# A change to a kernel

A Trainium2 kernel in raw Bass. Each change is traced through the code before it is run; then its result is given, and at the end why.

## The inputs

From the reference program:

~~~python
D_MODEL = 1024
BATCH = 1
SEQ = 512
DEPTH = 1
CTX_LEN = 256
GRID_W = 64
CHUNK = 64
N_DIR = 2
GLA_HEADS = 4
GLA_DK = 64
GLA_DV = 128
GLA_RANK = 16
GLA_TAU = 16.0
GLA_QK = GLA_HEADS * GLA_DK
GLA_V = GLA_HEADS * GLA_DV
GDN_HEADS = 4
GDN_DK = 128
GDN_DV = 128
GDN_QK = GDN_HEADS * GDN_DK
GDN_V = GDN_HEADS * GDN_DV
CONV_K = 3
CONV_CH = 2 * GDN_QK + GDN_V
EPS = 1e-6
SPLIT_SIZES = (GLA_QK, GLA_QK, GLA_V, GLA_V, N_DIR * GLA_RANK,
               GDN_QK, GDN_QK, GDN_V, GDN_V, N_DIR * GDN_HEADS, N_DIR * GDN_HEADS,
               2 * D_MODEL)
D_IN = sum(SPLIT_SIZES)
DEPTH_2 = 2
HEAD_DIM = 64
NSA_HEADS = 4
NSA_KV_HEADS = 1
CMP_LEN = 32
CMP_STRIDE = 16
CMP_HIDDEN = 128
SEL_BLOCK = 64
SEL_TOP = 16
NSA_WINDOW = 512
MLA_HEADS = 4
MLA_Q_RANK = 256
MLA_KV_RANK = 128
MLA_NOPE = 64
MLA_ROPE = 32
MLA_V = 64
ROPE_THETA = 10000.0
SWA_HEADS = 8
SWA_KV_HEADS = 1
SWA_WINDOW = 128
REL_BUCKETS = 32
REL_MAX_DIST = 512
N_BIAS_HEADS = NSA_HEADS + SWA_HEADS
NEG = -1e30
def setup_inputs(seed=0):
    out = dict(first_inputs(seed))
    for name, value in second_inputs(seed + 1).items():
        if name != "x":
            out[name + "_2"] = value
    return out
def setup_inputs(seed=0):
    import zlib
    import numpy as np
    out = dict(_drawn_inputs(seed))
    spreads = {}
    factors = {'c_ctx': 2.693,
     'gla_ub': 5.999,
     'gla_onorm': 4.464,
     'gdn_onorm': 4.427,
     'b_gate': 4.251,
     'mla_q_norm_2': 3.016,
     'swa_sinks_2': 6.147}
    for name, (base, spread) in spreads.items():
        noise = np.random.default_rng([zlib.crc32(name.encode()), seed]).standard_normal(out[name].shape)
        drawn = base * np.exp(spread * noise) if base else spread * noise
        out[name] = __import__('jax').numpy.asarray(drawn.astype(out[name].dtype))
    for name, factor in factors.items():
        out[name] = (out[name] * factor).astype(out[name].dtype)
    return out
~~~

## The kernel

This version passes the check below. Parts that the changes do not touch are left out, as marked.

~~~python
import itertools
import numpy as np
import concourse.bass as bass
from concourse import mybir
F32 = mybir.dt.float32
ACT = mybir.ActivationFunctionType
ALU = mybir.AluOpType
AX = mybir.AxisListType
EPS = 1e-6
NEG = -1e30
AQ, AK, AV, AG, ALR, BQ, BK, BV, BG, BB, MG = 0, 256, 512, 1024, 1536, 1568, 2080, 2592, 3104, 3616, 3632
N_Q, N_KV, N_G, M_CQ, M_CKV, M_KR, S_Q, S_KV, ZC = 0, 256, 640, 652, 908, 1036, 1068, 1580, 1708
C_ID, C_SEL, C_TRI, C_ONES, C_BLK, C_LVL, C_NST, C_INC, C_EYE, C_ROPE, C_OK, C_REV, C_HEAD, C_FOLD, C_BB = 0, 128, 130, 386, 514, 642, 1410, 1538, 1666, 1730, 1858, 1859, 1987, 1991, 2023
C_N = 2039
class Count:
    def __init__(self):
        self.n, self.at, self.final = 0, {}, False
    def __call__(self, *name):
        self.n += 1
        if name:
            self.at[name] = self.n
        return 1
    def __getitem__(self, name):
        name = name if isinstance(name, tuple) else (name,)
        return self.at[name] if self.final else self.at.get(name, 0)
    def mark(self, *name):
        self.at[name] = self.n
class Dry:
    def __getattr__(self, name):
        return lambda *a, **k: self
class Lane:
    def __init__(self, eng, sem=None, count=None):
        self.go, self.sem, self.count, self.seen = eng, sem, count, {}
    def wait_ge(self, sem, value):
        if value > self.seen.get(sem, 0):
            self.seen[sem] = value
            self.go.wait_ge(sem, value)
    @property
    def do(self):
        if self.count.n:
            self.wait_ge(self.sem, self.count.n)
        return self.go
class Banks:
    def __init__(self, whole):
        self.whole, self.banks = whole, [whole[:, 512 * i:512 * i + 512] for i in range(8)]
        self.k, self.ring, self.of, self.before, self.emptied = 0, list(range(8)), {}, {}, {}
    def begin(self):
        self.k, self.ring, self.now = 0, list(range(8)), {}
    def take(self, t, *name, bank=None):
        b = bank
        if b is None:
            b = self.ring[self.k % len(self.ring)]
            self.k += 1
        self.wait_empty(t, b, name)
        self.of[name] = b
        return self.banks[b]
    def wait_empty(self, t, b, name):
        if b in self.now:
            for sem, value in self.emptied.get(self.now[b], ()):
                t.wait_ge(sem, value)
        self.now[b] = name
    def take_two(self, t, *name, bank):
        for b in (bank, bank + 1):
            self.wait_empty(t, b, name)
        self.of[name] = bank
        return self.two(*name)
    def two(self, *name):
        b = self.of.get(name, 0)
        return self.whole[:, 512 * b:512 * b + 1024]
    def __getitem__(self, name):
        return self.banks[self.of.get(name, 0)]
    def empty(self, sem, count, *name):
        self.emptied[name] = self.emptied.get(name, ()) + ((sem, count.n),)
def program(nc, I, out):
    nc_allow = nc.allow_non_contiguous_dma(reason="small strided loads")
    nc_allow.__enter__()
    sv, sa, sg, st = (nc.alloc_semaphore(f"{e}_finished") for e in ("vector", "scalar", "gpsimd", "tensor"))
    nv, na, ng, nt = Count(), Count(), Count(), Count()
    counts = {"v": (sv, nv), "a": (sa, na), "g": (sg, ng), "t": (st, nt)}
    def landing(name):
        return nc.alloc_semaphore(f"{name}_landed")
    def meet(e, where):
        e.wait_ge(sv, nv["at", where])
        e.wait_ge(sa, na["at", where])
        e.wait_ge(sg, ng["at", where])
        e.wait_ge(st, nt["at", where])
        if where == "setup":
            e.wait_ge(s_br, 48)
            e.wait_ge(s_cst2, 16)
    TOT = 53184
    AR = nc.alloc_sbuf_tensor("AR", [128, TOT], F32)
    top = [0]
    def sb(n):
        a = AR[:, top[0]:top[0] + n]
        top[0] += n
        assert top[0] <= TOT, top[0]
        return a
    ps = Banks(nc.alloc_psum_tensor("PS", [128, 4096], F32))
    def mm(t, o, l, r, s, p):
        return t.matmul(o, l, r, start=s, stop=p, skip_group_check=True)
    RS, SLOT = 3, 4096
    ring = sb(RS * SLOT)
    s_ring = [landing(f"ring{i}") for i in range(RS)]
    wl = []
    def ring_slot(k):
        return k % RS if k < 16 else (1, 0, 2)[(k - 16) % RS]
    def before(k):
        return max(i for i in range(k) if ring_slot(i) == ring_slot(k))
    def wviews(k):
        views, off = [], 0
        for src, t, n in wl[k]:
            at = ring_slot(k) * SLOT + off
# ... lines 113 to 115 left out
    def wparts(k):
        return sum(len(src) if isinstance(src, list) else 1 for src, t, n in wl[k])
    def weights(t, k):
        t.wait_ge(s_ring[ring_slot(k)], 16 * sum(wparts(i) for i in range(k + 1) if ring_slot(i) == ring_slot(k)))
        return wviews(k)
# ... lines 121 to 143 left out
    W2 = len(wl)
    for l in range(2):
        w2 = I["w_in_2"][l].rearrange("(t p) n -> p t n", p=128)
        wo2 = I["w_out_2"][l].rearrange("(t p) n -> p t n", p=128)
        def cols(*parts):
            return ([w2[:, :, c:c + n] for c, n in parts], 8, sum(n for _, n in parts))
# ... lines 150 to 227 left out
        for half, ks in ((0, (0, 2)), (1, (1, 3))):
# ... lines 229 to 240 left out
    def setup_t(t):
# ... lines 242 to 251 left out
        for i, (k, lo, hi) in enumerate(BIAS):
            p = ps.take(t, "brow", k, lo, bank=i)
            mm(t.go, p[0:13, 0:hi - lo], rt[0:33, 0:13], oh[0:33, 640 * k + lo:640 * k + hi], True, True).then_inc(st, nt("brow", k, lo))
        ps.ring = [4, 5, 6, 7]
        def mod(k):
            t.wait_ge(s_wm[k], 16)
            p = ps.take(t, "mod", k, bank=k // 2 if k % 2 else None)
# ... lines 259 to 262 left out
        def mod_turned(k):
            t.wait_ge(sv, nv["mrow", k])
            p = ps.take(t, "modT", k, bank=2 + k // 2 if k % 2 else None)
# ... lines 266 to 276 left out
        ps.ring = list(range(8))
# ... lines 278 to 296 left out
    def low_rank(t, half):
        w, = weights(t, 0)
        for lo, hi in XC:
            hx, h = (hT, "hT") if lo else (hC, "hC")
            b = 4 if lo else 5
            p = ps.banks[b] if half else ps.take(t, "alr", lo, bank=b)
# ... lines 303 to 311 left out
    def queries(t, a, t0, t1):
        w, = weights(t, 1) if t0 >= 4 else wviews(1)
        t.wait_ge(s_aq, 16)
        p = ps.banks[6 + a] if t0 else ps.take(t, "aq", a, bank=6 + a)
# ... lines 316 to 341 left out
        v.do.scalar_tensor_tensor(out=bg, in0=vc("bmod", 8, 8), scalar=1.0, in1=vc("norm_g", 0, 8), op0=ALU.add, op1=ALU.mult).then_inc(sv, nv())
# ... lines 343 to 415 left out
        for half in range(2):
# ... lines 417 to 499 left out
    def gla_t(t):
        low_rank(t, 1)
        queries(t, 0, 4, 8)
        ps.ring = list(range(7))
# ... lines 504 to 522 left out
        ps.ring = list(range(8))
# ... lines 524 to 533 left out
        def gate_tile(a, lo=0, hi=8):
            p = ps.banks[6 + a % 2] if lo else ps.take(t, "ag", a, bank=6 + a % 2)
# ... lines 536 to 553 left out
        ps.ring = list(range(8))
        nt.mark("at", "gla")
    def gla_ends_t(t, hp, i, bank=None):
        n, a0, a1 = i // 2, 4 * (i % 2), 4 + 2 * (i % 2)
        t.wait_ge(sv, nv["kd", hp, n])
        p = ps.take(t, "kn", hp, n, a0, bank=bank)
# ... lines 560 to 566 left out
    def gla_sums_t(t, hp):
# ... lines 568 to 571 left out
        p = [ps.take(t, "ds", hp, b, bank=b) for b in range(6)]
# ... lines 573 to 583 left out
    def gla_scores_t(t, hp, a, banks):
        t.wait_ge(sv, nv["q", hp])
        t.wait_ge(sv, nv["k", hp])
        if a % 2 == 0:
            ps.take_two(t, "sc", hp, a // 2, bank=banks[a // 2])
# ... lines 589 to 599 left out
    def gla_out_t(t, hp, banks):
        for a in range(4):
            t.wait_ge(sv, nv["s", hp])
            p = ps.take_two(t, "oa", hp, a, bank=banks[a]).rearrange("p (h x) -> p h x", h=2)
# ... lines 604 to 660 left out
        v.do.scalar_tensor_tensor(out=U[:, qs, :], in0=U[:, qs, :], scalar=0.0, in1=E[:, qs, :], op0=ALU.min, op1=ALU.subtract).then_inc(sv, nv())
# ... lines 662 to 751 left out
    def gla_a(a_):
# ... lines 753 to 764 left out
        a_.do.activation(beta, pv[:, :, 0:8], ACT.Tanh, bias=0.0, scale=0.5).then_inc(sa, na("beta"))
        a_.wait_ge(sv, nv["u"])
        a_.do.activation(E, U, ACT.Abs, bias=0.0, scale=1.0).then_inc(sa, na())
        a_.do.activation(E, E, ACT.Exp, bias=0.0, scale=-1.0).then_inc(sa, na())
        a_.wait_ge(sv, nv["dt"])
        a_.do.activation(u2, u, ACT.Abs, bias=0.0, scale=1.0).then_inc(sa, na())
        a_.do.activation(u2, u2, ACT.Exp, bias=0.0, scale=-1.0).then_inc(sa, na())
        a_.wait_ge(s_tabs, 32)
        a_.do.activation(tabs[:, 0:8], tabs[:, 0:8], ACT.Exp, bias=0.0, scale=1.0).then_inc(sa, na())
        a_.do.activation(E, E, ACT.Ln, bias=one_c, scale=1.0).then_inc(sa, na())
        a_.do.activation(u2, u2, ACT.Ln, bias=one_c, scale=1.0).then_inc(sa, na("softplus"))
# ... lines 776 to 789 left out
        gla_ends_a(a_, 1, 0, exp=True)
        value(5)
        gla_ends_a(a_, 1, 1, exp=True)
# ... lines 793 to 819 left out
    def gla_keys_a(a_, hp, i0=0, i1=8):
# ... lines 821 to 1059 left out
    S = [SS_[:, 512 * n:512 * n + 512].rearrange("p (h d) -> p h d", h=4) for n in range(2)]
# ... lines 1061 to 1076 left out
    ORDER = [[0, 1, 2, 3, 4, 5], [1, 0, 5, 4, 3, 2]]
# ... lines 1078 to 1134 left out
    def rounds(main, chain, dense=None, late=None):
        left = iter([(x, i) for x in DENSE for i in range(LONG[x[0]])])
        ended = []
        for k in range(7):
            now = [main(n, k, ORDER[n][k]) for n in range(2)] if k < 6 else []
            now += [chain(k - 1)] if k else []
            for step in range(12):
                for x in now:
# ... lines 1143 to 1161 left out
    def delta_t(t):
# ... lines 1163 to 1165 left out
        def decay(n, k_):
            a = ORDER[n][k_]
            p = ps.take(t, "pg", n, k_, bank=4 + n)
# ... lines 1169 to 1172 left out
        def turn(k_):
            p = ps.take(t, "aT", k_, bank=4)
# ... lines 1175 to 1179 left out
        ps.ring = [b for b in range(8) if b not in (4, 5, ps.of["gam",])]
# ... lines 1181 to 1201 left out
        ps.ring = list(range(8))
        turn(0)
        def main(n, k_, a):
            for k in range(1, 6):
# ... lines 1206 to 1208 left out
                p = ps.take_two(t, "y", n, k_, k, bank=2 * n)
# ... lines 1210 to 1219 left out
                p = ps.take_two(t, "xx", n, k_, k, bank=2 * n)
# ... lines 1221 to 1234 left out
            if n == 0:
                for half in range(2):
                    ps.take(t, "uu", half, k_, bank=half)
# ... lines 1238 to 1244 left out
            if n == 1:
                p = [ps.take(t, "ww", h2, k_, bank=2 + h2) for h2 in range(2)]
# ... lines 1247 to 1257 left out
        def chain(k_):
# ... lines 1259 to 1261 left out
            for half in range(2):
                i = 2 * k_ + half
                if i:
                    p = ps.take(t, "ws", i, bank=4)
# ... lines 1266 to 1273 left out
                if isx:
                    p = ps.take(t, "qs", i, bank=5)
# ... lines 1276 to 1284 left out
                if i < 11:
                    t.wait_ge(sv, nv["vn", i])
                    p = [ps.take(t, "sn", i, h2, bank=4 + h2) for h2 in range(2)]
# ... lines 1288 to 1298 left out
            if isx:
                for n in range(2):
                    t.wait_ge(sg, ng["aq", n, k_])
                    t.wait_ge(sv, nv["vn", 2 * k_ + 1])
                    p = ps.take(t, "o2_", n, k_, bank=5 - n)
# ... lines 1304 to 1309 left out
        def dense(what, m, i):
            b = 6 + DENSE.index((what, m)) % 2
            if i == 0:
                ps.take(t, what, m, bank=b)
            p = ps.banks[b]
# ... lines 1315 to 1346 left out
        v.do.scalar_tensor_tensor(out=nbe, in0=eg, scalar=-1.0, in1=be, op0=ALU.mult, op1=ALU.mult).then_inc(sv, nv())
# ... lines 1348 to 1466 left out
    def delta_a(a_):
        meet(a_, "conv")
        a_.wait_ge(sv, nv["gam"])
        a_.do.activation(eg, gam, ACT.Exp, bias=0.0, scale=1.0).then_inc(sa, na("eg"))
        a_.wait_ge(sv, nv["ed"])
        a_.do.activation(ed, ed, ACT.Exp, bias=0.0, scale=1.0).then_inc(sa, na("ed"))
# ... lines 1473 to 1518 left out
        def late(what, m):
            if what == "mga":
# ... lines 1521 to 1523 left out
                a_.do.activation(sgm[:, m % 2, :], ps["mga", m][:, :], ACT.Tanh, bias=vc("bgate", m), scale=0.5).then_inc(sa, na("mga", m))
# ... lines 1525 to 1733 left out
    def gate_b(a, m):
        a.wait_ge(sv, nv["gb", m])
        a.do.activation(sgb[:, m, :], sgb[:, m, :], ACT.Tanh, bias=vc("bgate", 8 + m), scale=0.5).then_inc(sa, na("mgb", m))
# ... lines 1737 to 1753 left out
    def sums_of_weights(g, ka, kb, name, i):
        (wa,), (wb,) = weights(g, ka), weights(g, kb)
        k, what = divmod(i, 3)
# ... lines 1757 to 1771 left out
            e_.do.tensor_tensor(o, x, y, op).then_inc(sem, count(*name, "S", p))
# ... lines 1773 to 1811 left out
    hT2 = Tw(4096).rearrange("p (t n) -> p t n", t=8)
# ... lines 1813 to 1849 left out
    def turned_row_a(a_, l, a):
        for i in range(2):
            a_.wait_ge(st, nt["h2", l, a, i])
            a_.do.activation(hT2[:, 4 * i:4 * i + 4, 128 * a:128 * a + 128], ps["h2", l, a, i][:, :].rearrange("p (m n) -> p m n", m=4),
# ... lines 1854 to 1946 left out
        v.do.scalar_tensor_tensor(out=xns[l][:, a, :], in0=XR[:, a, :], scalar=nsm[:, a:a + 1], in1=pre_row[l], op0=ALU.mult, op1=ALU.mult).then_inc(sv, nv("xrow", l, a))
# ... lines 1948 to 1989 left out
    SZ = MXT = AR[:, keep0 + 4096:keep0 + 8192].rearrange("p (m n) -> p m n", m=8)
# ... lines 1991 to 2008 left out
    le, lf, lg, lh = (hT2[:, 4 * (i // 2):4 * (i // 2) + 4, 256 * (i % 2):256 * (i % 2) + 256] for i in range(4))
# ... lines 2010 to 2020 left out
    def sums_for_queries(g, l, p):
        w = weights(g, W2 + 10 * l + 2 + p // 2)[0]
# ... lines 2023 to 2067 left out
    def two_s(s, l):
        w0 = W2 + 10 * l
# ... lines 2070 to 2096 left out
    def pT(t, p, w, c, m, name):
        for t8 in range(8):
            x = mm(t.go, p[0:m, :], w[:, t8, c:c + m], hT2[:, t8, :], t8 == 0, t8 == 7)
        x.then_inc(st, nt(*name))
    def pN(t, p, w, c, n, a, name):
        for t8 in range(8):
            x = mm(t.go, p[:, 0:n], hT2[:, t8, 128 * a:128 * a + 128], w[:, t8, c:c + n], t8 == 0, t8 == 7)
        x.then_inc(st, nt(*name))
    def two_t(t, l):
        w0 = W2 + 10 * l
# ... lines 2107 to 2124 left out
        for k in range(4):
            for q in range(2):
                x = mm(t.go, p[64 * q:64 * q + 64, :], wk[:, 2 * k + q, :], hT2[:, 2 * k + q, :], k == 0, k == 3)
# ... lines 2128 to 2159 left out
            nt.mark("weights", w0 + 4 + kv)
        for kv in range(2):
            t.wait_ge(sv, nv["hp", l, kv])
            p = ps.take(t, "hs", l, kv)
            mm(t.go, p[:, 0:32], HP[kv], fold, True, True).then_inc(st, nt("hs", l, kv))
        t.wait_ge(s_up2, 16 * 7 * (l + 1))
        t.wait_ge(sv, nv["ct", l, 2])
        p = ps.take(t, "qr", l)
        for a in range(4):
            for k in range(2):
                x = mm(t.go, p[:, 128 * a:128 * a + 128], cqT[:, k, 128 * a:128 * a + 128], uq_rope[:, k, :], k == 0, k == 1)
        x.then_inc(st, nt("qr", l))
        for e in range(2):
            p = ps.take(t, "qn", l, e)
            for k in range(2):
                x = mm(t.go, p[:, :], uq[:, k, 128 * e:128 * e + 128], cqT[:, k, :], k == 0, k == 1)
            x.then_inc(st, nt("qn", l, e))
        for e in range(2):
            p = ps.take(t, "kn", l, e)
            mm(t.go, p[:, :], uk[:, 128 * e:128 * e + 128], ckT, True, True).then_inc(st, nt("kn", l, e))
        for i in range(2):
            p = ps.take(t, "vm", l, i)
            for a in (2 * i, 2 * i + 1):
                x = mm(t.go, p[:, 256 * (a % 2):256 * (a % 2) + 256], ckT[:, 128 * a:128 * a + 128], uv, True, True)
            x.then_inc(st, nt("vm", l, i))
        for kv in range(2):
            t.wait_ge(sv, nv["hs", l, kv])
            p = ps.take(t, "c", l, kv)
            if kv == 0:
                x = mm(t.go, p[0:64, 0:31], wc2[:, kv, :], HS[0][:, 0:31], True, True)
            else:
                x = mm(t.go, p[:, 0:64], HS4.rearrange("p h c -> p (h c)"), wc2[:, kv, :], True, True)
            x.then_inc(st, nt("c", l, kv))
        for i in range(8):
            out_gate(t, l, 7, i)
        t.wait_ge(sv, nv["rq", l])
        p = ps.take(t, "qt", l)
        for a in range(4):
            x = t.go.transpose(p[:, 128 * a:128 * a + 128], QR[:, a].rearrange("p h n -> p (h n)"), ident)
        x.then_inc(st, nt("qt", l))
        nt.mark("at", f"qkv{l}")
        for i in range(8):
            out_gate(t, l, 6, i)
    def out_gate(t, l, m, i, bank=None):
        k = W2 + 10 * l + 7 - m // 4
        w, = weights(t, k)
        if i == 0:
            ps.take(t, "sz", l, m, bank=bank)
# ... lines 2208 to 2223 stand in the diff
            v.wait_ge(st, nt["mc", l, a])
            v.do.tensor_copy(MC[:, a, :], ps["mc", l, a][:, 0:416]).then_inc(sv, nv("mc", l, a))
            ps.empty(sv, nv, "mc", l, a)
        sums_of_tokens(v, l)
        for a in range(4):
            v.wait_ge(st, nt["vn2", l, a])
            v.do.tensor_copy(VN_[:, a, :], ps["vn", l, a][:, 0:204]).then_inc(sv, nv("vn2", l))
            ps.empty(sv, nv, "vn", l, a)
        v.wait_ge(st, nt["sk", l])
        v.wait_ge(sg, ng["q0", l])
        v.wait_ge(sa, na["sk", l])
        for r in (slice(0, 64), slice(64, 128)):
            v.do.tensor_tensor(SKb[r, :, 1:129], ps["sk", l][r, :].rearrange("p (b j) -> p b j", b=4), SKx[r, :].rearrange("p (b j) -> p b j", b=4),
                               ALU.add).then_inc(sv, nv())
        ps.empty(sv, nv, "sk", l)
        v.wait_ge(st, nt["pe", l])
        v.do.tensor_copy(peT, ps["pe", l][:, 0:32]).then_inc(sv, nv("peT", l))
        ps.empty(sv, nv, "pe", l)
        v.wait_ge(s_sk, 16 * (l + 1))
        v.do.tensor_scalar(bias_c[:, :, 128:129], sinks.unsqueeze(2), -1.0, None, ALU.mult).then_inc(sv, nv())
        rope_v(v, MC[:, :, 384:400].unsqueeze(2), MC[:, :, 400:416].unsqueeze(2), 1)
        nv.mark("rk", l)
        v.wait_ge(sa, na["mcr", l])
        v.do.tensor_scalar(sm[:, 8:12], sm[:, 8:12], 0.5, None, ALU.mult).then_inc(sv, nv())
        rsq_v(v, sm[:, 8:16], sm[:, 8:16], 1.0 / 128, "mla", l)
        for a in range(4):
            v.do.tensor_scalar(MC[:, a, 0:256], MC[:, a, 0:256], sm[:, 8 + a:9 + a], None, ALU.mult).then_inc(sv, nv())
            v.do.tensor_scalar(MC[:, a, 256:384], MC[:, a, 256:384], sm[:, 12 + a:13 + a], None, ALU.mult).then_inc(sv, nv("mcn", l))
        v.wait_ge(sa, na["gates", l])
        v.do.tensor_scalar(gt_, gt_, 0.5, 0.5, ALU.mult, ALU.add).then_inc(sv, nv())
        v.do.tensor_scalar(gt_[:, 0, 0:12:3], gt_[:, 0, 0:12:3], rowok, None, ALU.mult).then_inc(sv, nv())
        for p in range(2):
            seven_queries_v(v, l, p)
        for dst, r0 in ((KS, 0), (KW, 64)):
            for r1 in (0, 64):
                v.do.tensor_copy(dst[r1:r1 + 64, :], KSW[r0:r0 + 64, :]).then_inc(sv, nv("ksw", l))
        for k in range(3):
            g = vc("qn", 2 * l + k) if k < 2 else vc("kvn", l)
            v.wait_ge(st, nt["ct", l, k])
            v.do.tensor_scalar(cqT[:, k, :] if k < 2 else ckT, ps["ct", l, k][:, :], g, None, ALU.mult).then_inc(sv, nv("ct", l, k))
            ps.empty(sv, nv, "ct", l, k)
        for p in range(2, 4):
            seven_queries_v(v, l, p)
        for kv in range(2):
            v.wait_ge(st, nt["hp", l, kv])
            v.do.tensor_copy(HP[kv], ps["hp", l, kv][:, 0:128]).then_inc(sv, nv("hp", l, kv))
            ps.empty(sv, nv, "hp", l, kv)
        v.wait_ge(st, nt["kr", l])
# ... lines 2272 to 2295 left out
        out_gate_v(v, l, 7)
# ... lines 2297 to 2311 left out
    def two_a(a_, l):
# ... lines 2313 to 2325 left out
        a_.do.activation(gt_, VN_[:, :, 128:140], ACT.Tanh, bias=0.0, scale=0.5).then_inc(sa, na("gates", l))
        for p in range(2):
            seven_queries_a(a_, l, p)
        a_.wait_ge(sv, nv["l7", l, 1])
        for kv in range(2):
            r0 = 64 * kv
            a_.do.activation(KC2[kv][0:64, :], KVC[r0:r0 + 64, :], ACT.Copy, bias=0.0, scale=1.0).then_inc(sa, na())
            a_.do.activation(KC2[kv][64:128, 0:511], KVC[r0:r0 + 64, 1:512], ACT.Copy, bias=0.0, scale=1.0).then_inc(sa, na("kvc", l))
        for p in range(2, 4):
            seven_queries_a(a_, l, p)
        for kv in range(2):
            a_.wait_ge(st, nt["hs", l, kv])
            a_.do.activation(HS[kv][:, 0:31], ps["hs", l, kv][:, 0:31], ACT.Tanh, bias=0.0, scale=0.5).then_inc(sa, na("hs", l, kv))
        a_.wait_ge(st, nt["qr", l])
        a_.wait_ge(sv, nv["ksw", l])
        a_.do.activation(QR.rearrange("p a h n -> p (a h n)"), ps["qr", l][:, :], ACT.Copy, bias=0.0, scale=-(96 ** -0.5)).then_inc(sa, na("qr", l))
        ps.empty(sa, na, "qr", l)
        for what, dst, scale in (("qn", QM, -(96 ** -0.5)), ("kn", KM, 1.0)):
            for e in range(2):
                a_.wait_ge(st, nt[what, l, e])
                for i in range(2):
                    a_.do.activation(dst[0:64, 2 * e + i, :], ps[what, l, e][64 * i:64 * i + 64, :], ACT.Copy, bias=0.0, scale=scale).then_inc(sa, na())
                ps.empty(sa, na, what, l, e)
        for i in range(2):
            a_.wait_ge(st, nt["vm", l, i])
            a_.do.activation(VM[:, 2 * i:2 * i + 2].rearrange("p a h n -> p (a h n)"), ps["vm", l, i][:, :], ACT.Copy, bias=0.0, scale=1.0).then_inc(sa, na())
            ps.empty(sa, na, "vm", l, i)
        out_gate_a(a_, l, 7)
        na.mark("at", f"qkv{l}")
    def two_g(g, l):
        ng.mark("at", f"layer{l}")
        g.wait_ge(st, nt["h2", l, 3, 1])
        for z in (SKb[:, :, 0:1], KC, HS4, Pc, RC[0][:, :, 31:32], RC[1][:, :, 31:32]):
            g.do.memset(z, 0.0).then_inc(sg, ng("q0", l))
        sums_for_queries(g, l, 0)
        rsq_g(g, sm[:, 8:16], "mla", l)
        for p in range(1, 4):
            sums_for_queries(g, l, p)
        g.wait_ge(sv, nv["peT", l])
        g.wait_ge(sa, na["kvc", l])
        for kv in range(2):
            src = bass.AP(tensor=KC2[kv].tensor, offset=KC2[kv].offset, ap=[list(KC2[kv].ap[0]), [2, 16], [16, 31]])
            g.do.tensor_tensor(RC[kv][:, :, 0:31], src, peT[:, 16 * kv:16 * kv + 16].unsqueeze(2).to_broadcast([128, 16, 31]),
                               ALU.add).then_inc(sg, ng("rc", l, kv))
        ng.mark("at", f"qkv{l}")
        meet(g, f"qkv{l}")
    JOBS = []
    for qb in range(4):
        JOBS += [(qb, *x) for x in (("slc", 0), ("win", 0), ("swa", 0), ("slc", 1), ("win", 1), ("swa", 1),
                                    ("mla", 0), ("swa", 2), ("mla", 1), ("swa", 3))]
# ... lines 2376 to 2387 stand in the diff
            return (0, 1, 129, [1]) if qb == 0 else (qb - 1, 2, 257, [0, 129])
        return 0, qb + 1, 128 * qb + 128, [128 * b for b in range(qb + 1)]
    def bias_for(qb, kind, h, nk):
        if kind == "swa":
            return bias_c[:, h, 257 - nk:257]
        return bias_a[:, 4 if kind == "mla" else h, 512 - nk:512]
    def bias_cmp(qb, nc):
        j0 = 415 - 128 * qb
        return bias_a[:, 0:4, j0:j0 + 16 * (nc - 1) + 1:16]
    def place(kind, a):
        k = 0 if kind != "swa" else 1
        c = 128 * (GROUP[k][kind] + a)
        return k, slice(c, c + 128)
    def narrow(j):
        return keys_of(JOBS[j][0], JOBS[j][1])[1] <= 2
    def halves(j):
        return ("both",) if narrow(j) else (0, 1)
    def by_vector(j, e):
        return j % 2 == 0 if e == "both" else e == 0
    def ends(j):
# ... lines 2408 to 2415 stand in the diff
            k0, nb, nk, at = keys_of(qb, kind)
            for e in range(2):
                r = slice(64 * e, 64 * e + 64)
                p = ps.take(t, "s", l, j, e, bank=next(rings[0]))
                if kind == "mla":
                    a_, b_ = QM[0:96, 2 * a + e, q], KM[0:96, 2 * a + e, 0:nk]
                elif kind == "swa":
                    c = 129 * k0 + at[0] if qb == 0 else 129 * k0 + 1
                    c = c - 1 if qb == 0 else c
                    a_, b_ = SQ[r, a, q], SK[r, c:c + nk]
                else:
                    a_, b_ = qT[r, a, q], (KS if kind == "slc" else KW)[r, 0:nk]
                mm(t.go, p[:, 0:nk], a_, b_, True, True).then_inc(st, nt("s", l, j, e))
        def score_cmp(qb):
            p = ps.take(t, "scc", l, qb, bank=next(rings[0]))
            for a in range(2):
                x = mm(t.go, p[:, 64 * a:64 * a + 64], qT[:, a, 128 * qb:128 * qb + 128], KC, True, True)
            x.then_inc(st, nt("scc", l, qb))
        def turn(j):
            qb, kind, a = JOBS[j]
            k0, nb, nk, at = keys_of(qb, kind)
            for e in range(2):
                t.wait_ge(sg, ng["normed", l, j, e])
                if e == 0 or not narrow(j):
                    p = ps.take(t, "pT", l, j, "both" if narrow(j) else e, bank=next(rings[1]))
                c = 256 * e if narrow(j) else 0
                for b in range(nb):
                    x = t.go.transpose(p[:, c + 128 * b:c + 128 * b + 128], PB[j % NJP][e][:, at[b]:at[b] + 128], ident)
                if e in halves(j):
                    x.then_inc(st, nt("pT", l, j, e))
            if narrow(j):
                x.then_inc(st, nt("pT", l, j, "both"))
        def turn_cmp(qb):
            t.wait_ge(sg, ng["pc", l, qb])
            p = ps.take(t, "pcT", l, qb, bank=next(rings[0] if qb else rings[1]))
            t.go.transpose(p[:, 0:128], Pc.rearrange("p h c -> p (h c)"), ident).then_inc(st, nt("pcT", l, qb))
        def product(j):
            qb, kind, a = JOBS[j]
            k0, nb, nk, at = keys_of(qb, kind)
            k, c = place(kind, a)
            if kind == ("slc", "swa")[k] and a == 0:
                ps.take(t, "o", l, qb, k, bank=6 + k)
            o = ps["o", l, qb, k]
            for e in halves(j):
                t.wait_ge(sv, nv["pT", l, j, e]) if by_vector(j, e) else t.wait_ge(sa, na["pT", l, j, e])
            for b in range(nb):
                for e in range(2):
                    if kind == "mla":
                        vv = VM[:, k0 + b, 2 * a + e, :]
                    else:
                        v0 = {"slc": 0, "win": 64, "swa": 140}[kind]
                        vv = VN_[:, k0 + b, v0:v0 + 64]
                    x = mm(t.go, o[64 * e:64 * e + 64, c], vv, PT[j % NJT][:, e, 128 * b:128 * b + 128],
                           b == 0 and kind != "win", b == nb - 1)
            x.then_inc(st, nt("pv", l, j))
        def product_cmp(qb, a):
            t.wait_ge(sv, nv["pcT", l, qb])
            o = ps["o", l, qb, 0]
            mm(t.go, o[:, 128 * a:128 * a + 128], VC[:, 2 * a:2 * a + 2, :].rearrange("p h d -> p (h d)"), PcT, False, True).then_inc(st, nt("pvc", l, qb))
        def turned(i):
            qb, at = divmod(i, PER)
            if TURN <= i < NJ + TURN:
                turn(i - TURN)
            if qb < 4 and at == CMP_TURN:
                turn_cmp(qb)
        def scored(i):
            qb, at = divmod(i, PER)
            if i < NJ:
                score(i)
            if qb < 4 and at == 0:
                score_cmp(qb)
        def summed(i):
            if PV <= i < NJ + PV:
                product(i - PV)
                qb, at = divmod(i - PV, PER)
# ... lines 2491 to 2500 stand in the diff
                summed(i), scored(i), filled(i), turned(i)
        w0 = W2 + 10 * l
        def started(p, i):
            qb = 3 if p else 0
            for k in range(2):
                t.wait_ge(sv, nv["mixed", l, qb, k])
        def ended(p, i):
            if l == 0 and (p, i) == (1, 3):
                for a in range(2):
                    turned_row(t, 1, a)
        seven_t(t, MXT, SSy, w0 + 8, w0 + 9, ("y2", l), started, ended)
    def out_of_psum(e_, sem, count, write, l, j, e):
        qb, kind, a = JOBS[j]
        w_ = 128 * keys_of(qb, kind)[1]
        e_.wait_ge(st, nt["pT", l, j, e])
        if j >= NJT:
            e_.wait_ge(st, nt["pv", l, j - NJT])
        p = ps["pT", l, j, e]
        if e == "both":
            src, dst = p.rearrange("p (e n) -> p e n", e=2)[:, :, 0:w_], PT[j % NJT][:, :, 0:w_]
        else:
            src, dst = p[:, 0:w_], PT[j % NJT][:, e, 0:w_]
        write(dst, src).then_inc(sem, count("pT", l, j, e))
        ps.empty(sem, count, "pT", l, j, e)
    def attn_v(v, l):
        meet(v, f"qkv{l}")
        def least(j):
            qb, kind, a = JOBS[j]
            k0, nb, nk, at = keys_of(qb, kind)
            for e in range(2):
                v.wait_ge(st, nt["s", l, j, e])
                if j >= NJP:
                    v.wait_ge(st, nt["pT", l, j - NJP, "both" if narrow(j - NJP) else e])
                v.do.tensor_tensor_reduce(PB[j % NJP][e][:, 0:nk], ps["s", l, j, e][:, 0:nk], bias_for(qb, kind, 2 * a + e, nk), 1.0, 3e38,
                                          ALU.add, ALU.min, mn[:, j % NJS, e:e + 1]).then_inc(sv, nv("min", l, j, e))
                ps.empty(sv, nv, "s", l, j, e)
        def norm(j):
            v.wait_ge(sa, na["p", l, j, 1])
            v.do.reciprocal(su[:, j % NJS, :], su[:, j % NJS, :]).then_inc(sv, nv("r", l, j))
        def least_cmp(qb):
            nc = 8 * qb + 7
            v.wait_ge(st, nt["scc", l, qb])
            if qb:
                v.wait_ge(st, nt["pcT", l, qb - 1])
            pv = ps["scc", l, qb][:, 0:128].rearrange("p (h c) -> p h c", h=4)[:, :, 0:nc]
            v.do.tensor_tensor(Pc[:, :, 0:nc], pv, bias_cmp(qb, nc), ALU.add).then_inc(sv, nv())
            ps.empty(sv, nv, "scc", l, qb)
            v.do.tensor_reduce(mnc, Pc[:, :, 0:nc], AX.X, ALU.min).then_inc(sv, nv("minc", l, qb))
        def norm_cmp(qb):
            v.wait_ge(sa, na["pc", l, qb])
            v.do.tensor_reduce(suc, Pc[:, :, 0:8 * qb + 7], AX.X, ALU.add).then_inc(sv, nv())
            v.do.reciprocal(suc, suc).then_inc(sv, nv())
            v.do.tensor_tensor(suc, suc, gt_[:, qb, 0:12:3], ALU.mult).then_inc(sv, nv("rc2", l, qb))
        def out_cmp(qb):
            v.wait_ge(st, nt["pcT", l, qb])
            if qb:
                v.wait_ge(st, nt["pvc", l, qb - 1])
            v.do.tensor_copy(PcT, ps["pcT", l, qb][:, 0:128]).then_inc(sv, nv("pcT", l, qb))
            ps.empty(sv, nv, "pcT", l, qb)
        def gated(qb, k):
            v.wait_ge(st, nt["pv", l, PER * qb + 8 + k])
            if k == 0:
                v.wait_ge(st, nt["pvc", l, qb])
            q = slice(128 * qb, 128 * qb + 128)
            v.do.tensor_tensor(MXT[:, 4 * k:4 * k + 4, q], ps["o", l, qb, k][:, :].rearrange("p (a n) -> p a n", a=4),
                               SZ[:, 4 * k:4 * k + 4, q], ALU.mult).then_inc(sv, nv("mixed", l, qb, k))
            ps.empty(sv, nv, "o", l, qb, k)
        def turned(i):
            for e in halves(i - TURN) if TURN <= i < NJ + TURN else ():
                if by_vector(i - TURN, e):
# ... lines 2571 to 2578 stand in the diff
            if i < NJ:
                least(i)
            if i % 2:
                turned(i)
            if qb < 4 and at == 0:
                least_cmp(qb)
            if qb < 4 and at == CMP_SUM:
                norm_cmp(qb)
            if qb < 4 and at == CMP_TURN:
                out_cmp(qb)
            if 1 <= i < NJ + 1:
                norm(i - 1)
            if i >= PV and ends(i - PV) is not None:
                gated((i - PV) // PER, ends(i - PV))
        name = ("y2", l)
        sums_of_rows(v, sv, nv, MXT, SSy[0], 0, name)
        def half(p, i, o, x, a, j):
            plus(v, o, name, p, i, x, "half", l, a, j)
            if i != 5:
                ps.empty(sv, nv, *name, p, i)
        def scaled(a, j, x):
            v.do.tensor_tensor(CP[a % 2][j], x, pst[:, 512 * j:512 * j + 512], ALU.mult).then_inc(sv, nv())
        def row(a):
            r = sm[:, 16 + a:17 + a]
            v.wait_ge(sa, na["squares", l, a])
            v.do.tensor_scalar(r, sm[:, 2 * a:2 * a + 1], sm[:, 2 * a + 1:2 * a + 2], 4096 * EPS, ALU.add, ALU.add).then_inc(sv, nv("rsq", "y", l, a))
            v.wait_ge(sg, ng["rsq", "y", l, a])
            for j in range(2):
                xv = XR[:, a, 512 * j:512 * j + 512]
                v.do.scalar_tensor_tensor(out=xv, in0=CP[a % 2][j], scalar=r, in1=xv, op0=ALU.mult, op1=ALU.add).then_inc(sv, nv("y", l, a))
        for p in range(2):
            v.wait_ge(sa, na["y2", l, p])
            half(p, 2, Cy[p][0][0], P1y[p], 2 * p, 0)
        v.wait_ge(sg, ng["pst", l])
        for p in range(2):
            u2, u3 = Cy[p][0][1], Cy[p][1][0]
            scaled(2 * p, 0, Cy[p][0][0])
            plus(v, u2, name, p, 6, P1y[p])
            ps.empty(sv, nv, *name, p, 6)
            plus(v, u3, name, p, 7, u2)
            ps.empty(sv, nv, *name, p, 7)
            half(p, 5, Cy[p][1][1], u3, 2 * p + 1, 1)
            plus(v, u2, name, p, 5, u2)
            ps.empty(sv, nv, *name, p, 5)
            scaled(2 * p + 1, 1, Cy[p][1][1])
            half(p, 3, u2, u2, 2 * p, 1)
            scaled(2 * p, 1, u2)
            row(2 * p)
            half(p, 4, u3, u3, 2 * p + 1, 0)
            scaled(2 * p + 1, 0, u3)
            row(2 * p + 1)
            for a in (2 * p, 2 * p + 1) if l == 0 else ():
                norm_row_v(v, a, 1)
    def attn_a(a_, l):
        meet(a_, f"qkv{l}")
        def expo(j):
            qb, kind, a = JOBS[j]
            nk = keys_of(qb, kind)[2]
            for e in range(2):
                P = PB[j % NJP][e][:, 0:nk]
                a_.wait_ge(sv, nv["min", l, j, e])
                if j >= NJS:
                    a_.wait_ge(sg, ng["normed", l, j - NJS, 1])
                a_.do.activation(P, P, ACT.Exp, bias=mn[:, j % NJS, e:e + 1], scale=-1.0, accum_out=su[:, j % NJS, e:e + 1]).then_inc(sa, na("p", l, j, e))
        def expo_cmp(qb):
            P = Pc[:, :, 0:8 * qb + 7]
            a_.wait_ge(sg, ng["subc", l, qb])
            a_.do.activation(P, P, ACT.Exp, bias=0.0, scale=-1.0).then_inc(sa, na("pc", l, qb))
        def turned(i):
            for e in halves(i - TURN) if TURN <= i < NJ + TURN else ():
                if not by_vector(i - TURN, e):
                    out_of_psum(a_, sa, na, lambda o, x: a_.do.activation(o, x, ACT.Copy, bias=0.0, scale=1.0), l, i - TURN, e)
        out_gate_a(a_, l, 6)
        for i in range(NJ + PV):
            if i % 2 == 0:
                turned(i)
            if i < NJ:
# ... lines 2656 to 2663 stand in the diff
        for p in range(2):
            first_of_seven(a_, P1y[p], ("y2", l), p)
        def squares(a, j):
            a_.wait_ge(sv, nv["half", l, a, j])
            a_.do.activation(PT[0][:, 0, :], Cy[a // 2][a % 2][j], ACT.Square, bias=0.0, scale=1.0, accum_out=sm[:, 2 * a + j:2 * a + j + 1]).then_inc(sa, na())
            na.mark("squares", l, a)
        for p in range(2):
            squares(2 * p, 0)
        for p in range(2):
            for a, j in ((2 * p + 1, 1), (2 * p, 1), (2 * p + 1, 0)):
                squares(a, j)
            for a in (2 * p, 2 * p + 1) if l == 0 else ():
                a_.wait_ge(sv, nv["y", l, a])
                norm_row_a(a_, a, MJ)
                na.mark("xn2", a)
            if l == 0 and p == 0:
                for a in range(2):
                    turned_row_a(a_, 1, a)
    def attn_g(g, l):
        w0 = W2 + 10 * l
        SUMS = [i for i in range(3 * PER, NJ) if JOBS[i][1] != "swa"]
        def normed(j):
            qb, kind, a = JOBS[j]
            nk = keys_of(qb, kind)[2]
            g.wait_ge(sv, nv["r", l, j])
            for e in range(2):
                P, r = PB[j % NJP][e][:, 0:nk], su[:, j % NJS, e:e + 1]
                if kind in ("slc", "win"):
                    c = 3 * (2 * a + e) + (1 if kind == "slc" else 2)
                    x = g.do.tensor_scalar(P, P, r, gt_[:, qb, c:c + 1], ALU.mult, ALU.mult)
                else:
                    x = g.do.tensor_scalar(P, P, r, one_c, ALU.mult, ALU.mult)
                x.then_inc(sg, ng("normed", l, j, e))
        for i in range(NJ):
# ... lines 2698 to 2704 stand in the diff
            if at == CMP_SUM + 1:
                g.wait_ge(sv, nv["rc2", l, qb])
                g.do.tensor_tensor(Pc[:, :, 0:nc], Pc[:, :, 0:nc], suc.unsqueeze(2).to_broadcast([128, 4, nc]), ALU.mult).then_inc(sg, ng("pc", l, qb))
            normed(i)
            if i in SUMS:
                sums_of_weights(g, w0 + 8, w0 + 9, ("y2", l), SUMS.index(i))
        for i in range(len(SUMS), 12):
            sums_of_weights(g, w0 + 8, w0 + 9, ("y2", l), i)
        g.wait_ge(s_pst, 16 * (l + 1))
        g.do.tensor_scalar(pst, pst, 32.0, None, ALU.mult).then_inc(sg, ng("pst", l))
        last_sum_of_weights(g, w0 + 8, ("y2", l), nt["y2", l, 1, 2])
        sums_of_rows(g, sg, ng, MXT, SSy[1], 1, ("y2", l))
        for p in range(2):
            for a in (2 * p, 2 * p + 1):
                rsq_g(g, sm[:, 16 + a:17 + a], "y", l, a)
            for a in (2 * p, 2 * p + 1) if l == 0 else ():
                rsq_g(g, nsm[:, a:a + 1], "row", 1, a)
    def sync(s):
        setup_s(s), gla_s(s), conv_s(s), yb_s(s), merge_s(s), wo_s(s)
        for l in range(2):
            two_s(s, l)
    def tensor(t):
        setup_t(t), gla_t(t), ya_t(t), conv_t(t), delta_t(t), yb_t(t), merge_t(t), wo_t(t)
        for l in range(2):
            two_t(t, l), attn_t(t, l)
    def vector(v):
        setup_v(v), gla_v(v), ya_v(v), conv_v(v), delta_v(v), yb_v(v), merge_v(v), wo_v(v)
        for l in range(2):
            two_v(v, l), attn_v(v, l)
    def scalar(a):
        setup_a(a), gla_a(a), ya_a(a), conv_a(a), delta_a(a), yb_a(a), merge_a(a), wo_a(a)
        for l in range(2):
            two_a(a, l), attn_a(a, l)
    def gpsimd(g):
        setup_g(g), gla_g(g), ya_g(g), conv_g(g), delta_g(g), yb_g(g), merge_g(g), wo_g(g)
        for l in range(2):
            two_g(g, l), attn_g(g, l)
    def run(fn, eng, sem, count):
        if count is not None:
            count.n = 0
        if fn is tensor:
            ps.begin()
        fn(Lane(eng, sem, count if count is not None else Count()))
    for fn, sem, count in ((tensor, st, nt), (vector, sv, nv), (scalar, sa, na), (gpsimd, sg, ng), (sync, None, None)):
        run(fn, Dry(), sem, count)
    for count in (nv, na, ng, nt):
        count.final = True
    with nc.Block() as block:
# ... lines 2753 to 2826 left out
~~~

## The check

Each version is built for the chip and then run in the instruction-level simulator with its race detector on. The run must end, and the outputs must be finite and agree with the reference within bounds. A version can fail by a data race, a semaphore race, a deadlock, NaN or inf, wrong values, a read of memory that it has not written, or a refusal by the build. The simulator fills memory that was never written with NaN and refuses most reads of bytes that still belong to an earlier tile.

## Change 1, to the kernel above

~~~diff
--- before.py
+++ after.py
@@ -2208,16 +2208,28 @@
         x = mm(t.go, ps["sz", l, m][:, :], w[:, i, 128 * (m % 4):128 * (m % 4) + 128], hT2[:, i, :], i == 0, i == 7)
         if i == 7:
             x.then_inc(st, nt("sz", l, m))
-            if m in (4, 2):
+    def half_gate(t, l, m, half, i):
+        k = W2 + 10 * l + 7 - m // 4
+        w, = weights(t, k)
+        if i == 0:
+            ps.take(t, "sz", l, m, half, bank=2 if half else (2, 5)[m % 2])
+        x = mm(t.go, ps["sz", l, m, half][:, 0:256], w[:, i, 128 * (m % 4):128 * (m % 4) + 128], hT2[:, i, 256 * half:256 * half + 256], i == 0, i == 7)
+        if i == 7:
+            x.then_inc(st, nt("sz", l, m, half))
+            if (m, half) in ((4, 1), (2, 1)):
                 nt.mark("weights", k)
-    def out_gate_v(v, l, m):
-        z = SZ[:, m, :]
-        v.wait_ge(sa, na["sz", l, m])
-        v.do.scalar_tensor_tensor(out=z, in0=z, scalar=1.0, in1=ps["sz", l, m][:, :], op0=ALU.add, op1=ALU.mult).then_inc(sv, nv())
-        ps.empty(sv, nv, "sz", l, m)
-    def out_gate_a(a_, l, m):
-        a_.wait_ge(st, nt["sz", l, m])
-        a_.do.activation(SZ[:, m, :], ps["sz", l, m][:, :], ACT.Tanh, bias=0.0, scale=0.5).then_inc(sa, na("sz", l, m))
+    def gate_of(l, m, *half):
+        n = 256 if half else 512
+        return SZ[:, m, 256 * sum(half):256 * sum(half) + n], ps[("sz", l, m) + half][:, 0:n]
+    def out_gate_v(v, l, m, *half):
+        z, p = gate_of(l, m, *half)
+        v.wait_ge(sa, na[("sz", l, m) + half])
+        v.do.scalar_tensor_tensor(out=z, in0=z, scalar=1.0, in1=p, op0=ALU.add, op1=ALU.mult).then_inc(sv, nv())
+        ps.empty(sv, nv, "sz", l, m, *half)
+    def out_gate_a(a_, l, m, *half):
+        z, p = gate_of(l, m, *half)
+        a_.wait_ge(st, nt[("sz", l, m) + half])
+        a_.do.activation(z, p, ACT.Tanh, bias=0.0, scale=0.5).then_inc(sa, na("sz", l, m, *half))
     def two_v(v, l):
         nv.mark("at", f"layer{l}")
         for a in range(4):
@@ -2376,12 +2388,13 @@
     NJ, PER = len(JOBS), 10
     TURN, PV = 4, 6
     CMP_EXP, CMP_SUM, CMP_TURN, CMP_PV = 1, 2, 5, {1: 0, 4: 1}
-    GATES = [(m, i) for m in (5, 4, 1, 0, 3, 2) for i in range(8)]
-    PER_JOB = 4
-    FILLED = len(GATES) // PER_JOB
+    GATE_TILES = (5, 4, 1, 0, 3, 2)
+    GATES = [(m, half, i) for half in range(2) for m in GATE_TILES for i in range(8)]
+    FIRST_JOBS, FILLED = 12, 30
     def gates_in(i):
-        x = GATES[PER_JOB * i:PER_JOB * i + PER_JOB]
-        return x, [m for m, k in x if k == 7]
+        j, k = divmod(max(0, i - FIRST_JOBS), 3)
+        x = GATES[4 * i:4 * i + 4] if i < FIRST_JOBS else GATES[48 + 8 * j + 3 * k:48 + 8 * j + min(8, 3 * k + 3)]
+        return x, [(m, half) for m, half, k in x if k == 7]
     GROUP = ({"slc": 0, "win": 0, "mla": 2}, {"swa": 0})
     def keys_of(qb, kind):
         if kind == "swa":
@@ -2408,8 +2421,8 @@
         return {8: 0, 9: 1}.get(j % PER)
     def attn_t(t, l):
         meet(t, f"qkv{l}")
-        few = itertools.cycle((0, 1)), itertools.cycle((3, 4))
-        all_ = itertools.cycle((2, 0, 1)), itertools.cycle((5, 3, 4))
+        rings_of = ((itertools.cycle((0, 1)), itertools.cycle((3, 4))), (itertools.cycle((5, 0, 1)), itertools.cycle((3, 4))),
+                    (itertools.cycle((5, 0, 1)), itertools.cycle((2, 3, 4))))
         def score(j):
             qb, kind, a = JOBS[j]
             q = slice(128 * qb, 128 * qb + 128)
@@ -2491,10 +2504,10 @@
                 if at in CMP_PV:
                     product_cmp(qb, CMP_PV[at])
         def filled(i):
-            for m, k in gates_in(i)[0]:
-                out_gate(t, l, m, k, bank=(2, 5)[m % 2])
+            for m, half, k in gates_in(i)[0]:
+                half_gate(t, l, m, half, k)
         for i in range(NJ + PV):
-            rings = few if i <= FILLED else all_
+            rings = rings_of[(i > FIRST_JOBS) + (i > FILLED)]
             if i % 2 == 0:
                 turned(i), filled(i), scored(i), summed(i)
             else:
@@ -2571,8 +2584,8 @@
                     out_of_psum(v, sv, nv, v.do.tensor_copy, l, i - TURN, e)
         out_gate_v(v, l, 6)
         for i in range(NJ + PV):
-            for m in gates_in(i - 1)[1] if i else ():
-                out_gate_v(v, l, m)
+            for x in gates_in(i - 1)[1] if i else ():
+                out_gate_v(v, l, *x)
             if i % 2 == 0:
                 turned(i)
             qb, at = divmod(i, PER)
@@ -2656,8 +2669,8 @@
                 expo(i)
             if i % 2:
                 turned(i)
-            for m in gates_in(i)[1]:
-                out_gate_a(a_, l, m)
+            for x in gates_in(i)[1]:
+                out_gate_a(a_, l, *x)
             qb, at = divmod(i, PER)
             if qb < 4 and at == CMP_EXP:
                 expo_cmp(qb)
@@ -2698,7 +2711,7 @@
             qb, at = divmod(i, PER)
             nc = 8 * qb + 7
             if i == SUMS[0]:
-                g.wait_ge(st, nt["sz", l, 3])
+                g.wait_ge(st, nt["sz", l, 2, 1])
             if at == 0:
                 g.wait_ge(sv, nv["minc", l, qb])
                 g.do.tensor_tensor(Pc[:, :, 0:nc], Pc[:, :, 0:nc], mnc.unsqueeze(2).to_broadcast([128, 4, nc]), ALU.subtract).then_inc(sg, ng("subc", l, qb))
~~~

### Trace

1. The diff, hunk by hunk.
 - `out_gate` loses its "weights" mark. The new `half_gate` computes a 256-column half of a gate tile under the name `("sz", l, m, half)`, in bank `2 if half else (2, 5)[m % 2]`, and marks "weights" at (4,1) and (2,1).
 - `gate_of`, `out_gate_v` and `out_gate_a` take an optional half, and touch `SZ[:, m, ...]` and the PSUM bank.
 - `GATES` becomes 96 entries. `FIRST_JOBS, FILLED = 12, 30`, with a new `gates_in`.
 - `rings_of` has three phases. Bank 5 joins the score ring after job 12, and bank 2 joins the transpose ring after job 30.
 - `filled` passes the half, and the vector and scalar loops pass pairs.
 - GpSimd at `SUMS[0]` waits for `nt["sz", l, 2, 1]`.

2. Does `gates_in` cover each entry once? For i = 0..11 it gives `GATES[4i:4i+4]`, entries 0..47, all with half 0. At i = 12, j,k = 0,0 gives 48:51; at 13, 51:54; at 14, 54:56 (`min(8, 9)` = 8). At i = 15, j = 1 gives 56:59. At i = 29, j,k = 5,2 gives 94:96. At i = 30, j = 6 gives 96:99, which is empty, and later slices are empty too. The comprehension keeps the pair whose k is 7. Half 0 ends tiles at i = 1,3,5,7,9,11 and half 1 at 14,17,20,23,26,29. Coverage is exact.

3. Names and shapes. `gate_of(l, m)` gives n = 512 at offset 0. With `half = (0,)` the tuple is truthy, so n = 256 at offset 0; with `(1,)` the offset is 256. `ps[("sz", l, m) + half]` is the same key that `ps.take(t, "sz", l, m, half, ...)` stores. The counters use the same tuple: `nt("sz", l, m, half)`, `na("sz", l, m, *half)`. Tiles 6 and 7 keep the short names on all three engines. The matmul moves `hT2[:, i, 256*half:256*half+256]` into 256 fp32 columns, half a bank, starting at partition 0. Any use of `nt["sz", l, m]` with m below 6 in omitted lines would fail by name; the printed use, on GpSimd, has been renamed.

4. Is each part of SZ ready before it is mixed? `gated(qb, k)` runs on vector at i = 10qb + 14 + k. qb 0 (i = 14, 15) and qb 1 (24, 25) read columns 0:256. The last half-0 tile ends at job 11 and vector finishes it at i = 12. qb 2 (34, 35) reads 256:384; half 1 ends at job 29 and vector finishes it at i = 30. SZ and MXT are the same memory, so could a late gate overwrite a mixed result? Late gates write columns 256:512 only, while qb 0 and 1 wrote 0:256. Disjoint.

5. Does weight tile w0+6 survive its second pass? Half 1 of tiles 5 and 4 reads it in jobs 12..17, after w0+7 was used for 1, 0, 3, 2. `ring_slot` has period 3 for these k, so w0+9 replaces w0+6 and w0+10 replaces w0+7. The release mark `nt.mark("weights", k)` now comes at (4,1), job 17, and at (2,1), job 29, the last reads of each. The loader's lines are omitted; by `before(k)` and these marks the loads follow. A second `weights(t, w0+6)` asks for a value already in `seen`, so no new wait appears beside increments from w0+9. GpSimd first needs w0+9 at job 30, after job 17, and nothing tensor does up to job 17 depends on that load.

6. PSUM bank ownership. `wait_empty` waits for the emptied entries of `self.now[b]`, whatever name holds the bank, and `out_gate_v` registers `ps.empty(sv, nv, "sz", l, m, *half)`. Bank 5: its last gate is (3,0), job 9, emptied at vector i = 10; the score ring takes it at i = 13. Bank 2: (2,0) ends at job 11 and (5,1) takes it at job 12; (2,1) ends at 29 and transposes take it at i = 31. Vector's read follows scalar's through `na`, so the vector count covers both readers. The Trainium skill says a first matmul clears the written-bits of the whole bank; no other accumulation group is open in bank 2 during a gate, and scores and transposes use 5, 0, 1 and 3, 4.

7. Can one bank for half 1 deadlock? Every tile start follows the previous end by one job: at i = 15, `filled(15)` waits for vector's gate work at the top of iteration 15. That needs scalar's `out_gate_a` in iteration 14, which follows `expo(14)`, hence `least(14)` and `score(14)`; all need tensor iterations up to 14. Vector's remaining iteration 14 work, including `gated(0, 0)`, needs `product(8)` in `summed(14)`. Tensor issues all of iteration 14 before 15. At the even start i = 12, `turned(12)` precedes `filled(12)` and needs only normed(8); scalar's iteration 11 needs `turned(11)`, issued at the end of tensor iteration 11. No cycle.

8. Do the narrower transposes block? For i = 24..30, jobs with three key blocks take both banks 3 and 4. `turn(22)` at i = 26 waits for both halves of job 21, copied by vector and scalar in iteration 25 after `least(25)` and `expo(25)`; those need `scored(25)`, which precedes `turned(25)`. The copies also wait for `pv(21 - NJT)`. NJT is in omitted lines, but with NJT at least 2 this is `summed(25)` or earlier. The old ring of three already made the second take wait for the previous wide job's first half, which carries the same pv wait. `turn_cmp` for qb 1..3 uses the score ring, so no third transpose bank is needed. Closed.

9. Phase switches. `score(13)` takes 5 and 0; bank 0 last held a score of job 12 or earlier, emptied by vector through iteration 12. At i = 30 the two scores and `scc` fill 5, 0, 1; `score(31)` waits on iteration 30's `least` or `least_cmp`, which need nothing from tensor 31. `turned(31)` takes 2 and 3, both emptied by the end of iteration 30.

10. hT2 is now read until job 29. GpSimd's first sums are at i = 30, since `JOBS[30]` is ("slc", 0) of qb 3. Its wait is `nt["sz", l, 2, 1]`, the last gate matmul of all, and of GpSimd's normed values that matmul's iteration needs only those of jobs up to 25. If those sums reuse hT2, the read is ordered. Other reuse in omitted lines cannot be checked, but the rest of the printed tail work (`first_of_seven`, `turned_row`) comes after job 45.

11. Forecast: no fault found. The riskiest new access is the second read of w0+6 and of hT2 after job 12; it closes with the mark at `((4, 1), (2, 1))` and with the wait on `nt["sz", l, 2, 1]`. The remaining doubt lies in omitted loader lines. The version should pass.

Verdict before the run: it passes the check (chance of passing: 87 in 100).

### Result

The version passed the check. It also gave the right result on a Trainium2 chip.

## Why change 1 passed

A near version failed with a data race:

~~~text
PsumBankConflict: PSUM bank conflict (core 0): Activation READ(PS) and the earlier PE WRITE(PS) both use PSUM bank 2, partitions 0-31, and nothing orders them: the earlier instruction is PE instruction #3903 and engine Activation is only synchronized with PE instructions through #3899.
Prior Instruction I-4509 :  PE Matmult out=[dt.float32@PS_set+1280:[[4096, 128], [1, 256]]] in=[dt.float32@AR_set+17331:[[53184, 128], [1, 256]], dt.float32@AR_set+9728:[[53184, 128], [1, 128]]] start_tensor_calc=False stop_tensor_calc=False tile_size=(128, 128) tile_position=(0, 0) 
[cut]
~~~

From that version to this one (the hunks that bear on the fault; 2 others are left out):

~~~diff
--- before.py
+++ after.py
@@ -44,5 +44,4 @@
     def __init__(self, whole):
         self.whole, self.banks = whole, [whole[:, 512 * i:512 * i + 512] for i in range(8)]
-        self.banks += [whole[:, 1024:1280], whole[:, 1280:1536]]
         self.k, self.ring, self.of, self.before, self.emptied = 0, list(range(8)), {}, {}, {}
     def begin(self):
@@ -61,10 +60,4 @@
                 t.wait_ge(sem, value)
         self.now[b] = name
-    def halve(self):
-        self.now.update({k: self.now[2] for k in (8, 9) if 2 in self.now})
-    def join(self, t):
-        for k in (8, 9):
-            self.wait_empty(t, k, ("joined",))
-        self.now[2] = ("joined",)
     def take_two(self, t, *name, bank):
         for b in (bank, bank + 1):
@@ -2220,20 +2213,22 @@
         w, = weights(t, k)
         if i == 0:
-            ps.take(t, "sz", l, m, half, bank=8 + GATE_TILES.index(m) % 2)
-        x = mm(t.go, ps["sz", l, m, half], w[:, i, 128 * (m % 4):128 * (m % 4) + 128], hT2[:, i, 256 * half:256 * half + 256], i == 0, i == 7)
+            ps.take(t, "sz", l, m, half, bank=2 if half else (2, 5)[m % 2])
+        x = mm(t.go, ps["sz", l, m, half][:, 0:256], w[:, i, 128 * (m % 4):128 * (m % 4) + 128], hT2[:, i, 256 * half:256 * half + 256], i == 0, i == 7)
         if i == 7:
             x.then_inc(st, nt("sz", l, m, half))
             if (m, half) in ((4, 1), (2, 1)):
                 nt.mark("weights", k)
-    def gate_of(m, *half):
-        return SZ[:, m, 256 * half[0]:256 * half[0] + 256] if half else SZ[:, m, :]
+    def gate_of(l, m, *half):
+        n = 256 if half else 512
+        return SZ[:, m, 256 * sum(half):256 * sum(half) + n], ps[("sz", l, m) + half][:, 0:n]
     def out_gate_v(v, l, m, *half):
-        z = gate_of(m, *half)
+        z, p = gate_of(l, m, *half)
         v.wait_ge(sa, na[("sz", l, m) + half])
-        v.do.scalar_tensor_tensor(out=z, in0=z, scalar=1.0, in1=ps[("sz", l, m) + half], op0=ALU.add, op1=ALU.mult).then_inc(sv, nv())
+        v.do.scalar_tensor_tensor(out=z, in0=z, scalar=1.0, in1=p, op0=ALU.add, op1=ALU.mult).then_inc(sv, nv())
         ps.empty(sv, nv, "sz", l, m, *half)
     def out_gate_a(a_, l, m, *half):
+        z, p = gate_of(l, m, *half)
         a_.wait_ge(st, nt[("sz", l, m) + half])
-        a_.do.activation(gate_of(m, *half), ps[("sz", l, m) + half], ACT.Tanh, bias=0.0, scale=0.5).then_inc(sa, na("sz", l, m, *half))
+        a_.do.activation(z, p, ACT.Tanh, bias=0.0, scale=0.5).then_inc(sa, na("sz", l, m, *half))
     def two_v(v, l):
         nv.mark("at", f"layer{l}")
@@ -2511,9 +2507,6 @@
             for m, half, k in gates_in(i)[0]:
                 half_gate(t, l, m, half, k)
-        ps.halve()
         for i in range(NJ + PV):
-            rings = few if i < FILLED else all_
-            if i == FILLED:
-                ps.join(t)
+            rings = rings_of[(i > FIRST_JOBS) + (i > FILLED)]
             if i % 2 == 0:
                 turned(i), filled(i), scored(i), summed(i)
~~~

The easiest place to break is bank 2, which takes six half-1 gate tiles in a row. The code keeps it right with `bank=2 if half else (2, 5)[m % 2]`: each new tile calls `wait_empty`, which waits for the vector's `ps.empty(sv, nv, "sz", l, m, *half)`. That vector instruction itself waits for `na[("sz", l, m) + half]`, so scalar's read of the bank is over too.

The near version split bank 2 into entries 8 and 9, `whole[:, 1024:1280], whole[:, 1280:1536]`, and alternated tiles with `bank=8 + GATE_TILES.index(m) % 2`. Each entry had its own owner, so a tile in one half waited for nothing in the other. The message shows this: PE writes 256 columns at `PS_set+1280`, the second half, with nothing ordering it against an Activation read in bank 2. The reader is likely `out_gate_a` on the other half.

The message reports the clash by bank and partitions 0-31, and the Trainium skill's PSUM page gives the rule: two engines that access one bank and quadrant at the same time collide, even at disjoint columns. The kept version holds one 256-column tile at a time in a whole bank.

The trace in hindsight. The forecast was right. Step 6 decided it: bank ownership passes through `wait_empty`, and vector's count covers scalar's read. It did not name same-bank, different-column access as the danger.

Step 8 is false in "`turn(22)` at i = 26 waits for both halves of job 21": job 22 is ("swa", 0), narrow, so it takes one bank and waits for one half. Step 9 is false in "`turned(31)` takes 2 and 3": job 27 is ("swa", 2), narrow, so only bank 2 is taken. Step 7's "needs only normed(8)" is incomplete: `turn(8)` also takes a transpose bank, so `wait_empty` makes it wait for vector's copy of job 6, made in iteration 10. None of these changes a conclusion.

Steps 5, 8 and 10 rested partly on left-out loader lines, `NJT` and hT2 reuse. The pass settles those doubts for the simulator; the correct chip result agrees, without proving every order.

To carry over. When a change halves a PSUM tile, check that ownership is still tracked per whole bank, because an engine reading one half collides with TensorE writing the other half on the same quadrant.
